# A change to a kernel

A Trainium2 kernel in Tile. Each change is traced through the code before it is run; then its result is given, and at the end why.

## The inputs

From the reference program:

~~~python
D_MODEL = 1024
BATCH = 1
SEQ = 1024
DEPTH = 1
DEC_BATCH = 1
DEC_SEQ = 32
PAST_LEN = 256
CHUNK = 64
N_META = 16
Q_BLOCK = 128
HEAD_DIM = 64
DIFF_HEADS = 4
FOX_HEADS = 8
DIFF_QK = DIFF_HEADS * 2 * HEAD_DIM
DIFF_V = DIFF_HEADS * 2 * HEAD_DIM
FOX_W = FOX_HEADS * HEAD_DIM
MIX = DIFF_V + FOX_W
SPLITS = (DIFF_QK, DIFF_QK, DIFF_V, FOX_W, FOX_W, FOX_W, FOX_HEADS, MIX)
IN_COLS = sum(SPLITS)
NORM_EPS = 1e-6
SUBLN_EPS = 1e-5
NEG = -1e30
kernel_name = "hymba_diff_fox_streaming_encoder"
_first_inputs = setup_inputs
_narrow_inputs = setup_inputs
~~~

The reference program's inputs, by name, type and shape:

~~~text
x_prompt: float32 [1, 1024, 1024]
x_sample: float32 [1, 32, 1024]
cache_diff_k: float32 [1, 1, 272, 4, 2, 64]
cache_diff_v: float32 [1, 1, 272, 4, 128]
cache_fox_k: float32 [1, 1, 272, 8, 64]
cache_fox_v: float32 [1, 1, 272, 8, 64]
cache_fox_logf: float32 [1, 1, 272, 8]
meta_tokens: float32 [16, 1024]
w_in: float32 [1, 1024, 4104]
b_forget: float32 [1, 8]
norm_g: float32 [1, 1024]
w_out: float32 [1, 1024, 1024]
lambda_q1: float32 [1, 64]
lambda_k1: float32 [1, 64]
lambda_q2: float32 [1, 64]
lambda_k2: float32 [1, 64]
subln_g: float32 [1, 128]
final_norm_g: float32 [1024]
~~~

## The kernel

This version passes the check below. Parts that the changes do not touch are left out, as marked.

~~~python
import heapq
from contextlib import ExitStack
import concourse.bass as bass
import concourse.tile as tile
from concourse import mybir
from concourse.masks import make_identity
from concourse._compat import with_exitstack
F32 = mybir.dt.float32
F32R = mybir.dt.float32r
BF16 = mybir.dt.bfloat16
F16 = mybir.dt.float16
AF = mybir.ActivationFunctionType
ALU = mybir.AluOpType
AX = mybir.AxisListType
NT = 1072
L = 272
# ... lines 17 to 27 stand in the diff
FOX_POOL = (2, 3, 5, 6, )
GATE_POOL = (1, 3, 4, )
K_POOL = (1, 2, 3, 4, 6, 7, )
# ... lines 31 to 47 left out
class Hold:
    def __init__(self, ring, size=1, top=False):
        self.ring, self.size, self.top, self.users, self.at, self.live = ring, size, top, 0, None, False
class Task:
    def __init__(self, eng, cost, fn, prio, deps, acq, use, move, spare):
        self.eng, self.cost, self.fn, self.prio, self.acq, self.move, self._spare = eng, cost, fn, prio, acq, move, spare
# ... lines 54 to 59 left out
        deps = [d for d in deps if d is not None]
# ... lines 61 to 71 left out
class Graph:
# ... lines 73 to 75 left out
        self.arena = arena
        self.spans = []
    def add(self, eng, cost, fn, prio, deps=(), acq=(), use=(), move=0.0, spare=()):
        t = Task(eng, cost, fn, prio, deps, acq, use, move, spare)
        t.seq = len(self.tasks)
        self.tasks.append(t)
        return t
# ... lines 83 to 98 left out
        spare = list(t.spare)
# ... lines 100 to 121 left out
    def order(self):
# ... lines 123 to 192 left out
        assert n == len(self.tasks), f"{len(self.tasks) - n} tasks wait forever: " + str(
# ... lines 194 to 206 left out
):
    nc = tc.nc
    pe, act, dve, pool, sp = nc.tensor, nc.scalar, nc.vector, nc.gpsimd, nc.sync
    mm = pe.matmul
# ... lines 211 to 218 stand in the diff
    def T(shape, dt, tag, bufs=1):
        return sb.tile(shape, dt, tag=tag, name=tag, bufs=bufs)
    def PSUM(tag):
        return ps.tile([128, 512], F32, tag=tag, name=tag, bufs=RINGS[tag])
    def r32(ap):
        return ap.bitcast(F32)
    def sub_r(eng, out, a, hi):
        eng.tensor_tensor(out=out, in0=a, in1=r32(hi), op=ALU.subtract)
    def c_mm(n, k=1):
        return k * max(107.0, 0.417 * n)
    def c_act(n, k=1):
        return MARGIN * k * (75.0 + 0.84 * n)
    def c_dve(n, k=1):
        return MARGIN * k * (65.0 + 1.05 * n)
    def c_ts(n):
        return MARGIN * (100.0 + 1.1 * n)
    def c_pool(n, k=1):
        return MARGIN * k * (100.0 + 2.2 * n)
    def dma(fn, prio, deps=(), acq=(), use=(), kb=128, n=1, spare=(), cost=480.0):
        t = add("sp", cost * n, fn, prio, deps, acq, use, 2.85 * kb, spare)
        t.n = n
        return t
# ... lines 241 to 253 left out
    sv_d = s_diff_v[0, 0].rearrange("t h e -> t (h e)")
    sk_f = s_fox_k[0, 0].rearrange("t h e -> t (h e)")
    sv_f = s_fox_v[0, 0].rearrange("t h e -> t (h e)")
# ... lines 257 to 262 stand in the diff
    ident = T([128, 128], F32, "ident")
    identb = T([128, 128], BF16, "identb")
    ident2b = T([32, 64], BF16, "ident2b")
    comb = T([64, 32], F32, "comb")
    comb2 = T([128, 64], F32, "comb2")
# ... lines 268 to 273 stand in the diff
    subg = T([128, 1], F32, "subg")
# ... lines 275 to 281 stand in the diff
    hTh, hTl = hT[:, 0:8], hT[:, 8:16]
    arena = T([128, ARENA], F32, "arena")
    col = [0]
    def stat(n=128):
        c = col[0]
        col[0] += 1
        return stats[:n, c:c + 1]
# ... lines 289 to 291 left out
    def A(h, n, rows=128):
        assert h.ring == "arena" and n <= h.size
        return arena[:rows, h.at:h.at + n]
    def consts():
# ... lines 296 to 336 left out
        def f5():
            lt = A(lth, 256).rearrange("p (i e) -> p i e", i=4)
            for i, v in enumerate((lambda_q1, lambda_q2, lambda_k1, lambda_k2)):
                sp.dma_start(out=lt[:, i, :], in_=v.broadcast_to([128, 64]))
            sp.dma_start(out=subg, in_=subln_g.rearrange("a p -> p a"))
            sp.dma_start(out=bfg[32:40], in_=b_forget.rearrange("a p -> p a"))
# ... lines 343 to 349 stand in the diff
            dve.tensor_tensor(out=lp, in0=lt[:, 0:2], in1=lt[:, 2:4], op=ALU.mult)
            dve.tensor_reduce(out=ls, in_=lp, axis=AX.X, op=ALU.add)
            dve.tensor_scalar(out=subg, in0=subg, scalar1=-0.4, scalar2=None, op0=ALU.mult)
        t6 = add("dve", 600, f6, 504, [t_l], [lph], [lth])
        t7 = add("act", 100, lambda: act.activation(out=le, in_=ls, func=AF.Exp), 504, [t6])
# ... lines 355 to 364 left out
    cn = {}
    lam3 = [stat() for _ in range(3)]
    def rstd_tasks(fs, cost, ss, n, bias, prio, deps, use, by=None):
        v, r0, t, r = stat(n), stat(n), stat(n), stat(n)
        def f1():
            fs()
            act.activation(out=r0, in_=ss, func=AF.Ln, scale=1.0 / 1024.0, bias=bias[:n])
            act.activation(out=r0, in_=r0, func=AF.Exp, scale=-0.5)
# ... lines 373 to 380 left out
        t1 = add("act", cost + 330, f1, prio, deps, [], use)
# ... lines 382 to 384 left out
    def x_tasks():
        gh = Hold("G")
# ... lines 387 to 397 left out
        for o, j in enumerate(XO):
# ... lines 399 to 403 left out
            def fl(j=j, xh=xh):
                if j == 8:
                    sp.dma_start(out=A(xh, 1024)[0:32], in_=xs)
                    sp.dma_start(out=A(xh, 1024)[32:48], in_=meta_tokens)
                else:
                    sp.dma_start(out=A(xh, 1024), in_=xp[128 * j:128 * j + 128])
# ... lines 410 to 413 left out
            def fs(xh=xh, n=n, ss=ss, part=part):
                act.activation(out=part(1).bitcast(BF16), in_=A(xh, 1024, n), func=AF.Square, accum_out=ss)
# ... lines 416 to 427 left out
                    def ft(half=half, xh=xh, loc=loc, n=n, m=m, pt=pt):
                        t = loc["t"] = PSUM(pt).rearrange("p (k n) -> p k n", k=m)
                        for k in range(m):
                            pe.transpose(t[:, k, :n], A(xh, 1024, n)[:, 512 * half + 128 * k:512 * half + 128 * k + 128],
                                         ident[:n, :n])
# ... lines 433 to 437 left out
                    def fl(half=half, pieces=pieces, m=m, loc=loc):
                        for a, w, c in pieces:
                            h = hTh[:, 4 * half:4 * half + m, c:c + w]
                            dve.tensor_tensor(out=hTl[:, 4 * half:4 * half + m, c:c + w], in0=loc["t"][:, :, a:a + w], in1=h,
                                              op=ALU.subtract)
# ... lines 443 to 464 left out
            for a, w, c in pieces:
                hT_ready[c] = dma(lambda a=a, w=w, c=c, wh=wh: sp.dma_start_transpose(
                    out=hT[:, :, c:c + w], in_=A16(wh, 0, 2048)[a:a + w]), pr if c < S0 else -825, [tl], [], [wh],
                    kb=5 * w, cost=1190.0)
    def hT_deps(c0, c1):
        return [t for c, t in hT_ready.items() if c0 <= c < c1]
    def w_col(kind, p):
        if kind == "g":
# ... lines 473 to 493 stand in the diff
        x = "Wg" if key[0] == "g" and key[1] < LATE else "W"
        rh, wh = Hold("raw"), Hold(x)
        loc = {}
        c = w_col(*key)
        prio = EV(prio)
        a, u = stat(), stat()
        loc["u"] = u
        def fl():
            loc["raw"] = T([128, 8, 128], F32, "raw", RINGS["raw"])
            loc["hi"] = T([128, 8, 128], F16, x + "hi", RINGS[x])
            loc["lo"] = T([128, 8, 128], F16, x + "lo", RINGS[x])
            sp.dma_start(out=loc["raw"], in_=wi[:, :, c:c + 128])
# ... lines 506 to 512 stand in the diff
                pool.tensor_scalar(out=loc["raw"], in0=loc["raw"], scalar1=sc, scalar2=1.0, op0=ALU.mult, op1=ALU.mult)
            ts = add("pool", c_ts(1024), fp, prio, [ts, cn["gs"]], [], [rh])
            th = add("act", c_act(1024), lambda: act.activation(out=loc["hi"], in_=loc["raw"], func=AF.Copy), prio, [ts],
                     [], [rh, wh])
# ... lines 517 to 520 left out
        if key[1] in W_POOL.get(key[0], ()):
# ... lines 522 to 527 left out
        to = add("dve", c_dve(1024), lambda: dve.scalar_tensor_tensor(
            out=loc["lo"], in0=loc["raw"], scalar=sc, in1=loc["hi"], op0=ALU.mult, op1=ALU.subtract),
            prio, [th], [], [rh, wh])
        w_done.append(to)
        return loc, wh, to
    V = {}
    K = {}
    Q = {}
# ... lines 536 to 542 left out
    def split_v(eng, p, dst, src):
        if p < 4:
            d = dst.rearrange("p t (x e) -> p t x e", x=2)
            eng.tensor_copy(out=d[:, :, 0], in_=src)
            sub_r(eng, d[:, :, 1], src, d[:, :, 0])
        else:
            d = dst.rearrange("p t (h x e) -> p t h x e", h=2, x=2)
            s = src.rearrange("p t (h e) -> p t h e", h=2)
# ... lines 551 to 557 stand in the diff
            slots.append((S0, 32, 9) if c0 else (0, 16, 8))
        nf = sum(1 for s in slots if s[1] == 128)
        j0 = slots[0][2]
        ph = Hold("tr")
        v = V.get(p) if kind == "v" else None
        sh = v["sh"] if v else Hold("stg")
        def ft():
            t = PSUM("tr").rearrange("p (s e) -> p s e", s=4)
            for s, (c, n, _) in enumerate(slots):
                pe.transpose(t[:n, s, :], loc["zT"][:, c - c0:c - c0 + n], ident)
            loc["nt"] = t
        tt = add("pe", 107 * len(slots), ft, prio, [tz, cn["id"]], [ph], [zh])
        def rows():
            if v:
                return v["st"][:, j0:j0 + nf], v["st"][:slots[-1][1], slots[-1][2]]
            return loc["stg"][:, 0:nf], loc["stg"][:slots[-1][1], 3]
        def fs():
            if not v:
# ... lines 576 to 584 stand in the diff
        def fo():
            sp.dma_start(out=prow[16 + 128 * j0:16 + 128 * (j0 + nf)].rearrange("(s p) e -> p s e", p=128),
                         in_=rows()[0])
            if c0 == 0:
                sp.dma_start(out=prow[0:16], in_=rows()[1])
            if c1 == NT:
                sp.dma_start(out=srow, in_=rows()[1])
        dma(fo, max(prio, 0), [ts], [], [sh], kb=64 * nf, n=2 if small else 1)
# ... lines 593 to 597 left out
    def v_tasks(p, prio):
        v = V[p]
        ts, sh, vh = v["t"], v["sh"], v["hold"]
# ... lines 601 to 603 left out
            pool.tensor_copy(out=v["new"], in_=v["st"][:32, 9])
        v["t_new"] = add("pool", 550, fw, prio, ts, [nh], [sh])
        v["nh"] = nh
        a, b, mx, sc, u = (stat() for _ in range(5))
        U[p] = u
        if p < 4:
            ug = UG[p] = stat()
        def f1():
            dve.tensor_reduce(out=a, in_=v["st"][:, 0:8].rearrange("p t e -> p (t e)"), axis=AX.X, op=ALU.max,
                              apply_absolute_value=True)
# ... lines 614 to 629 stand in the diff
            return [(dst[:, :, 128 * h:128 * h + 64], dst[:, :, 128 * h + 64:128 * h + 128], src[:, :, 64 * h:64 * h + 64])
                    for h in range(2)]
        def f4():
            v["vn"] = T([128, 8, 256], F16, "vn", RINGS["vn"])
            v["vm"] = T([48, 1, 256], F16, "vm", RINGS["vn"])
# ... lines 635 to 650 left out
    def proj_tasks(kind, p, prio, step=0.1):
        key = (kind, p)
        W, wh, tw = w_tasks(key, prio)
        groups = (GROUPS if p else GROUPS_0) if kind in "kv" else GROUPS_Q
# ... lines 655 to 664 left out
        for gi, (c0, c1) in enumerate(groups):
            n = c1 - c0
            ph = Hold("pj")
            loc = {}
            prev = [tw, begun] + hT_deps(c0, c1)
            for part in range(3):
                def f(gi=gi, part=part, c0=c0, c1=c1, loc=loc):
# ... lines 672 to 680 stand in the diff
                        mm(out, (W["hi"], W["hi"], W["lo"])[w][:, k, :], (hTh, hTl, hTh)[w][:, k, c0:c1],
                           start=i == 0, stop=i == 23)
                if kind == "q":
                    first_acq = [Q[p]["hold"][gi]]
                own = gi == 0 or kind == "q"
                acq = ([ph] + (first_acq if own else [])) if part == 0 else []
                use = [wh] + ([ph] if part else []) + (first_acq if part or not own else [])
# ... lines 688 to 690 left out
            proj_pe.append(t)
            z = lambda loc=loc, n=n: loc["pj"][:, :n]
            pr = EV(prio) + 0.001 * gi
            if kind in "kv":
# ... lines 695 to 704 stand in the diff
                    for m, (a, b) in enumerate(((0, 64), (64, 128))):
                        pool.tensor_scalar(out=K[p]["t"][m][a:b, c0:c1], in0=z()[a:b], scalar1=1.0, scalar2=1.0,
# ... lines 707 to 730 stand in the diff
                    loc["e"] = T([128, 416], F32, "ge", RINGS["ge"])
                    loc["r"] = T([128, 416], F32, "gr", RINGS["ge"])
                    act.activation(out=loc["e"][:, :n], in_=z(), func=AF.Exp, scale=u)
                def f2(n=n, loc=loc):
                    dve.tensor_scalar(out=loc["e"][:, :n], in0=loc["e"][:, :n], scalar1=1.0, scalar2=1e38,
                                      op0=ALU.add, op1=ALU.min)
                def f3(n=n, loc=loc):
# ... lines 738 to 748 left out
                t3 = add("act", c_act(n, 2), f3, pr, [t2], [], [eh])
# ... lines 750 to 752 left out
                gate_done[p, gi] = dma(lambda p=p, c0=c0, c1=c1, n=n, loc=loc: sp.dma_start(
                    out=gate_s[128 * p:128 * p + 128, c0:c1], in_=loc["e"][:, :n]), pr, [t4], [], [eh], kb=n / 2)
        if kind == "k":
            K[p]["dup"] = []
            for i in range(2):
# ... lines 758 to 774 stand in the diff
        loc = {}
        def fl():
            sp.dma_start(out=A(wh, 64).rearrange("p (k h) -> p k h", k=8), in_=wi[:, :, 3072:3080])
        tl = dma(fl, prio, [], [wh])
        wa, wu = stat(), stat()
        ta = add("dve", 140, lambda: dve.tensor_reduce(out=wa, in_=A(wh, 64), axis=AX.X, op=ALU.add,
                                                       apply_absolute_value=True), prio, [tl], [], [wh])
        wsc, ts = scale_tasks(wa, prio, [ta], [(1.0, gscale[2], wu)])
# ... lines 783 to 789 left out
        tw = add("pool", 400, fw, prio, [ts, cn["gs"]], [zh], [wh])
        tw = add("dve", 140, lambda: dve.scalar_tensor_tensor(
            out=loc["wf"][:, :, 32:40], in0=loc["raw"], scalar=wsc, in1=loc["wf"][:, :, 0:8], op0=ALU.mult,
            op1=ALU.subtract), prio, [tw], [], [zh, wh])
        last = []
        for gi, (c0, c1) in enumerate(GROUPS):
            n = c1 - c0
            ph = Hold("pj")
            def fm(c0=c0, c1=c1, n=n, gi=gi):
                pj = PSUM("pj")
                for k in range(8):
                    mm(pj[:40, :n], loc["wf"][:, k, :], hTh[:, k, c0:c1], start=k == 0, stop=False)
                    mm(pj[:40, :n], loc["wf"][:, k, :], hTl[:, k, c0:c1], start=False, stop=k == 7)
                loc[gi] = pj
# ... lines 804 to 813 left out
        ph = Hold("pj")
# ... lines 815 to 853 left out
        def fo():
            pl = p_fox_logf[0, 0]
            sp.dma_start(out=pl[16:1040].rearrange("(j p) h -> p j h", p=128), in_=lf[:, 0:8])
            sp.dma_start(out=pl[0:16], in_=lf[:16, 8])
            sp.dma_start(out=s_fox_logf[0, 0], in_=lf[:32, 9])
# ... lines 859 to 861 left out
        for part, js in enumerate(((8, 0, 1, 2), (3, 4, 5, 6), (7,))):
# ... lines 863 to 872 left out
            def fa(js=js, part=part):
                t, F = loc["F", part], A(Fh, 1040, NH)
                for i, j in enumerate(js):
                    if j == 8:
                        dve.tensor_copy(out=F[:, 0:16], in_=t[:NH, 0:16])
                    else:
                        c = 16 + 128 * j
                        dve.tensor_scalar(out=F[:, c:c + 128], in0=t[:NH, 128 * i:128 * i + 128],
                                          scalar1=F[:, c - 1:c], scalar2=None, op0=ALU.add)
# ... lines 882 to 888 stand in the diff
                b = 16 + 256 * gg
                dve.tensor_scalar(out=A(gh, n, NH), in0=F[:, :n], scalar1=F[:, b:b + 1], scalar2=None, op0=ALU.subtract)
            tg = add("dve", 65 + 0.6 * n, fg, prio, carry, [gh], [Fh])
            G_done[gg] = dma(lambda gg=gg, n=n, gh=gh: sp.dma_start(
                out=G_s[:, 1040 * gg:1040 * gg + n], in_=A(gh, n, NH)), prio, [tg], [], [gh])
        ph, FSh, GSh = Hold("pj"), Hold("arena", LS), Hold("arena", LS)
        def fm():
# ... lines 896 to 909 left out
        ts = add("dve", 1000, fs, prio, [tm], [FSh, GSh], [ph])
# ... lines 911 to 918 left out
    def bias_tasks(p, hd, gg, prio, G_done):
        h = Hold("G")
        loc = {}
        if p < 4:
            sl = 2.0 ** (-2 * (p + 1))
            eh = Hold("arena", 1040)
# ... lines 925 to 947 stand in the diff
    def meta_tile(w, nb):
        return A16(w, 2 * nb, 2 * nb + 128).rearrange("p (s c) -> p s c", c=16)
    def meta_keys(x):
        return x[:, 0:16].unsqueeze(1).broadcast_to([128, 8, 16])
    def unit_tasks(p, hd, gg, prio, bias, av):
# ... lines 953 to 956 left out
        for bi in range(2):
# ... lines 958 to 961 left out
            P = {}
            rec = {}
            for m in maps:
# ... lines 965 to 967 left out
                for ci, (a, b) in enumerate(ch):
# ... lines 969 to 983 left out
                    deps = qd + [K[p]["dup"][m], cn["c"], bt] + K[p]["lo"]
                    if ci:
                        deps.append(ts)
                    ts = add("pe", c_mm(b - a, 2) + (56 if mask else 0), fs, prio + 0.5, deps,
                             [sh] + ([ph] if ci == 0 else []), [Q[p]["hold"][0 if i < 2 else 1 if i < 5 else 2], K[p]["hold"]] + ([ph] if ci else []),
                             spare=() if ci else ([nk] if p < 4 and m == 0 else []) + [nb + 64, nb + 64])
                    new = stat()
# ... lines 991 to 998 stand in the diff
                te = add("act", c_act(nk) + 150, lambda ph=ph, nk=nk, mn=mn, sm=sm: act.activation(
                    out=A(ph, nk), in_=A(ph, nk), func=AF.Exp, scale=-1.0, bias=mn, accum_out=sm), prio + 0.4, [tr_], [], [ph])
                def fq(r=r, rk=rk, sm=sm, m=m):
                    dve.reciprocal(out=r, in_=sm)
# ... lines 1003 to 1025 left out
                def fl(nb=nb, w=w, ph=P[0], nk=nk, on_pool=on_pool):
                    x = A(ph, nk)
                    for o, h, a, b in ((nb, 0, 16, nk), (2 * nb + 16, 2 * nb, 0, 16)):
                        (pool if on_pool else dve).tensor_tensor(
                            out=A16(w, o, o + b - a), in0=x[:, a:b], in1=A16(w, h, h + b - a), op=ALU.subtract)
# ... lines 1031 to 1040 left out
                def fl(nb=nb, w=w, ph=P[m], nk=nk, rk=rec[m][2]):
                    x = A(ph, nk)
                    for o, h, a, b in ((nb, 0, 16, nk), (2 * nb + 16, 2 * nb, 0, 16)):
                        dve.scalar_tensor_tensor(out=A16(w, o, o + b - a), in0=x[:, a:b], scalar=rk, in1=A16(w, h, h + b - a),
                                                 op0=ALU.mult, op1=ALU.subtract)
# ... lines 1046 to 1055 left out
                    def fl(nb=nb, w=w, ph=P[m], nk=nk):
                        x = A(ph, nk)
                        for o, h, a, b in ((nb, 0, 16, nk), (2 * nb + 16, 2 * nb, 0, 16)):
                            pool.tensor_tensor(out=A16(w, o, o + b - a), in0=x[:, a:b], in1=A16(w, h, h + b - a),
                                               op=ALU.subtract)
# ... lines 1061 to 1099 left out
    def fin_tasks(p, get, ah, dep, n, d0, prio, u=1.0, ug=1.0):
        loc = {}
        x = "s" if n == 32 else ""
        fh, mh = Hold(x + "fin"), Hold(x + "mx")
# ... lines 1104 to 1106 left out
            def f1():
                mx = loc["mx"] = T([128, n], F32, x + "mx", RINGS[x + "mx"])
                for s in range(2):
                    act.activation(out=mx[64 * s:64 * s + 64], in_=get()[64 * s:64 * s + 64, n * s:n * s + n], func=AF.Copy)
# ... lines 1111 to 1113 left out
            def f1():
                loc["t"] = T([64, 2 * n], F32, x + "ft")
                act.activation(out=loc["t"], in_=get()[64:128, 0:2 * n], func=AF.Identity, scale=u[64:128])
# ... lines 1117 to 1125 left out
        def f1():
            loc["o"] = T([128, n], F32, x + "ft")
            loc["q"] = T([128, n], F32, x + "fs")
            act.activation(out=loc["o"], in_=get()[:, :n], func=AF.Identity, scale=ug)
            act.activation(out=loc["q"], in_=get()[:, :n], func=AF.Square, scale=u)
        t1 = add("act", c_act(n, 2), f1, prio, [dep], [fh], [ah])
        sh = Hold("sc")
        def fs():
            loc["qh"], loc["ql"] = [T([128, n], F32R, f"fq{i}") for i in range(2)]
            pool.tensor_scalar(out=loc["qh"], in0=loc["q"], scalar1=1.0, scalar2=1.0, op0=ALU.mult, op1=ALU.mult)
            sub_r(pool, loc["ql"], loc["q"], loc["qh"])
# ... lines 1137 to 1145 left out
        t2 = add("pe", 2 * c_mm(n), f2, prio, [t1, cn["c"]], [sh], [fh])
# ... lines 1147 to 1150 left out
        t3 = add("act", c_act(n, 2), f3, prio, [t2], [], [fh, sh])
# ... lines 1152 to 1162 left out
            dve.tensor_tensor(out=loc["mx"], in0=loc["o"], in1=v, op=ALU.mult)
# ... lines 1164 to 1166 left out
    def sample_tasks(p, prio, G_done):
# ... lines 1168 to 1172 left out
        def fl():
            kr = s["k"] = T([128, 3, 128], F32, "ckr")
            sp.dma_start(out=kr[:, 0:2], in_=ck[0:256, c:c + 128].rearrange("(j p) e -> p j e", p=128))
            sp.dma_start(out=kr[:16, 2], in_=ck[256:272, c:c + 128])
# ... lines 1177 to 1197 left out
        hold_k = [Hold("ksh"), Hold("ksl")]
        ph = Hold("sc")
        def ft():
            t = s["t"] = PSUM("sc")
            for j, n in ((0, 128), (1, 128), (2, 16)):
                pe.transpose(t[:, 128 * j:128 * j + n], s["k"][:n, j], ident[:n, :n])
# ... lines 1204 to 1213 left out
        th = add("act", c_act(L, 4), fh, prio, [tt], hold_k[:1], [ph])
        tl = [add("dve", c_dve(L, 2), flo, prio, [th], hold_k[1:], [ph, hold_k[0]])]
        def fvp():
            vr = s["v"]
            pool.tensor_copy(out=vr[0:32, 0], in_=v["new"])
            vs = s["vs"] = T([128, 3, 256], F32R, "vs")
# ... lines 1220 to 1222 left out
        sh, Ph = Hold("sc"), Hold("sP")
        mn, sm, r = stat(64), stat(64), stat(64)
        def fs():
# ... lines 1226 to 1232 stand in the diff
                mm(o, a, b, start=i == 0, stop=i == len(ops) - 1)
            ops = [(t[:64, 32:LS], a, b) for a, b in zip(qz, (s["h", 0], s["h", 1], s["l"]))]
# ... lines 1235 to 1241 stand in the diff
            dve.tensor_tensor_reduce(out=s["P"], in0=s["s"][:64, :LS], in1=s["g"], scale=1.0, scalar=3e38,
                                     op0=ALU.add, op1=ALU.min, accum_out=mn)
        tr_ = add("dve", c_dve(LS), fr, prio, [ts, tg], [Ph], [sh, gh])
        samp["ttr", p] = tr_
        te = add("act", c_act(LS), lambda: act.activation(out=s["P"], in_=s["P"], func=AF.Exp, scale=-1.0, bias=mn,
                                                          accum_out=sm), prio, [tr_], [], [Ph])
# ... lines 1248 to 1254 left out
        th_, hh = Hold("sc"), Hold("sph")
# ... lines 1256 to 1300 left out
    def out_tasks(prio, last_q):
        gh = Hold("G")
        loc = {}
# ... lines 1304 to 1310 left out
        parts = stats[:, a0:a0 + 8]
        uo = stat()
        def load(k, lw, pr, deps, own, use, spare=()):
            rh = Hold("raw")
            def fl():
                lw["raw"] = T([128, 8, 128], F32, "raw", RINGS["raw"]).rearrange("p k c -> p (k c)")
                sp.dma_start(out=lw["raw"], in_=wo[:, k])
            return rh, dma(fl, pr, deps, [rh] + own, use, kb=512, spare=spare)
# ... lines 1319 to 1327 left out
        ws, wparts, wholds, wloads = [], [], [], []
        wk = {}
        al = slice(0, 1024)
        for o, k in enumerate((0, 1, 2, 3, 4, 5, 6, 7)):
            lw = {}
            pr = WOUT + 10 + o
            own, use, deps, spare = [], [], [tsc], []
            if k < 4:
# ... lines 1336 to 1360 stand in the diff
                if e == "pool":
# ... lines 1362 to 1368 stand in the diff
            ws.append(t3)
            if k < 4:
                wloads.append(t1)
            wparts.append(part)
            wholds.append(h)
        for t, (c0, n, j) in enumerate([(1024, 32, 8)] + [(128 * j, 128, j) for j in range(8)]):
            pr = prio + 10 * t
            rh, bh, xh, wh = Hold("arena", 1024), Hold("arena", 1024), Hold("arena", 1024), Hold("W")
# ... lines 1377 to 1416 left out
            for half, (e0, e1) in enumerate(zip(cuts, cuts[1:])):
# ... lines 1418 to 1448 left out
                tf = add("dve", c_dve(e1 - e0), lambda half=half, o=o, n=n, xc=xc, u=u, w=e1 - e0: dve.scalar_tensor_tensor(
                    out=xc(), in0=o["pj", half][:n, 0:w], scalar=u[:n], in1=xc(), op0=ALU.mult, op1=ALU.add),
                    pr, [tp, tz], [], [ph, xh])
                def fs(half=half, xc=xc, ss=ss, n=n, jh=jh, e0=e0, e1=e1):
                    act.activation(out=A(jh, 512, n)[:, e0 // 2:e1 // 2].bitcast(BF16), in_=xc(),
                                   func=AF.Square, accum_out=ss[half])
# ... lines 1455 to 1464 left out
            for half in range(2):
# ... lines 1466 to 1474 left out
                dma(lambda xh=xh, n=n, c0=c0, j=j, cs=cs: sp.dma_start(
                    out=y_prompt[0, c0:c0 + n, cs] if j < 8 else y_sample[0, :, cs], in_=A(xh, 1024, n)[:, cs]),
                    pr, [tn], [], [xh], kb=2 * n)
    def f1():
        make_identity(nc, ident)
# ... lines 1480 to 1485 stand in the diff
        for i in range(WARM):
            mm(t[:, 0:128], ident, ident, start=True, stop=True)
    if WARM:
        add("pe", WARM * 320.0, fwm, -2000, [cn["id"]], [wmh])
# ... lines 1490 to 1493 left out
    WOUT = FILL + 200
# ... lines 1495 to 1498 left out
    G_done = None
# ... lines 1500 to 1504 left out
        av = {}
        dist = None
        for u, (hd, gg) in enumerate(units):
# ... lines 1508 to 1512 left out
    done = -1
    for idx, (kind, p) in enumerate(order):
        if kind == "f":
            G_done = forget_tasks(900)
            continue
        if kind == "g" and p >= LATE:
            proj_tasks(kind, p, FILL + 10 * (idx - p + LATE) + p - LATE, 3.0)
        else:
            proj_tasks(kind, p, FILL + 10 * idx if p or kind == "g" else FIRST[kind])
        if kind == "q":
# ... lines 1523 to 1529 stand in the diff
        for t in seq:
            t.fn()
# ... lines 1532 to 1543 left out
def kernel(**inputs):
# ... lines 1545 to 1551 left out
    for name in _INS:
        a = _np.ascontiguousarray(inputs[name])
        arrays[f"in_{name}_dram"] = a
        args.append(nc.dram_tensor(f"in_{name}_dram", a.shape, _mybir.dt.from_np(a.dtype), kind="ExternalInput").ap())
    for i, (shape, dtype) in enumerate(_OUTS):
        dt = _mybir.dt.from_np(_np.dtype(dtype))
        args.append(nc.dram_tensor(f"out_{i}_dram", shape, dt, kind="ExternalOutput").ap())
# ... lines 1559 to 1562 left out
~~~

## The check

Each version is built for the chip and then run in the instruction-level simulator with its race detector on. The run must end, and the outputs must be finite and agree with the reference within bounds. A version can fail by a data race, a semaphore race, a deadlock, NaN or inf, wrong values, a read of memory that it has not written, or a refusal by the build. The simulator fills memory that was never written with NaN and refuses most reads of bytes that still belong to an earlier tile. Tile gives a tile its slot at its first write; tiles of one tag take their slots in the order in which the code first writes them, while other ready work may be reordered; a deadlock over slots is found when the kernel is built. The race detector takes semaphore waits and drains, with what follows from them, as order. Queue order serves between TensorE's matmuls and transposes, except in the row-tile case below; on another engine it does not order a compute instruction's write after an earlier compute instruction's read, whatever the distance. It also counts as data races, when nothing orders them, two engines on one PSUM bank and 32-partition quadrant, reads included; two matmuls from different row tiles of one tiling mode into one bank and quadrant; and two Pool instructions in which different Q7 cores both read or both write the same 16 partitions, the cores being counted from each operand's start partition. A wait on an engine's compute instruction covers its earlier compute instructions. Most reads of SBUF or PSUM bytes last written under another tensor's name are refused, padding included.

## Change 1, to the kernel above

~~~diff
--- before.py
+++ after.py
@@ -17,11 +17,13 @@
 LS = 304
 NH = 8
 BIG = 1e30
+UP = 1.0 + 2.0 ** -6
+DOWN = 2.0 ** -19
 S0 = 1040
 GROUPS_0 = [(0, 144), (144, 400), (400, 656), (656, 1072)]
 GROUPS = [(0, 272), (272, 656), (656, 1072)]
 GROUPS_Q = [(16, 272), (272, 656), (656, 1072)]
-ARENA = 11752
+ARENA = 12700
 HOPS = [400.0, 300.0], [500.0, 300.0]
 LATE = 5
 DIFF_POOL = (0, 1, 2, 3, 5, 6, 7, )
@@ -211,8 +213,8 @@
     sb = ctx.enter_context(tc.tile_pool(name="sb", bufs=1))
     ps = ctx.enter_context(tc.tile_pool(name="ps", bufs=1, space=bass.MemoryType.PSUM))
     dr = ctx.enter_context(tc.tile_pool(name="dr", bufs=1, space=bass.MemoryType.DRAM))
-    RINGS = {"pj": 3, "sc": 2, "tr": 1, "av": 2, "stv": 1, "raw": 2, "W": 3, "Wg": 2, "zT": 2, "stg": 2, "vn": 2, "K": 2,
-             "Q0": 1, "Q1": 1, "Q2": 1, "ge": 2, "G": 2, "kr": 1, "vr": 1, "vs": 1, "ksh": 1, "ksl": 1, "sP": 1,
+    RINGS = {"pj": 3, "sc": 2, "tr": 1, "av": 2, "stv": 1, "raw": 2, "W": 3, "Wg": 2, "zT": 2, "stg": 2, "vn": 2, "K": 3,
+             "Q0": 2, "Q1": 2, "Q2": 2, "kq": 2, "diag": 2, "ge": 2, "G": 2, "kr": 1, "vr": 1, "vs": 1, "ksh": 1, "ksl": 1, "sP": 1,
              "sph": 1, "sX": 1, "gs": 1, "fin": 1, "sfin": 1, "mx": 2, "smx": 1, "vnew": 2}
     g = Graph(RINGS, ARENA)
     add = g.add
@@ -257,6 +259,7 @@
     mix_s = dr.tile([1024, 1056], F32, tag="mix_s", name="mix_s")
     gate_s = dr.tile([1024, NT], F32, tag="gate_s", name="gate_s")
     G_s = dr.tile([NH, 4 * 1040], F32, tag="G_s", name="G_s")
+    G_t = dr.tile([NH, 4 * 1040], F32, tag="G_t", name="G_t")
     Gs_s = dr.tile([NH, LS], F32, tag="Gs_s", name="Gs_s")
     mix_v = mix_s.rearrange("(k p) c -> p k c", p=128)
     gate_v = gate_s.rearrange("(k p) c -> p k c", p=128)
@@ -268,6 +271,7 @@
     mkb = T([128, 128], BF16, "mkb")
     tri = T([128, 128], F32, "tri")
     onesm = T([128, 128], F32, "onesm")
+    onesb = T([128, 128], BF16, "onesb")
     onesr = T([128, 128], F32R, "onesr")
     eps1 = T([128, 1], F32, "eps1")
     eps2 = T([128, 1], F32, "eps2")
@@ -275,7 +279,7 @@
     lamn = T([128, 1], F32, "lamn")
     bfg = T([40, 1], F32, "bfg")
     qz = [T([128, 64], F32R, f"qz{m}") for m in range(3)]
-    stats = T([128, 976], F32, "stats")
+    stats = T([128, 1112], F32, "stats")
     lf = T([128, 10, NH], F32, "lf")
     cl = T([128, 3, NH], F32, "cl")
     hT = T([128, 16, NT], F16, "hT")
@@ -343,7 +347,7 @@
             for j, n in ((0, 128), (1, 128), (2, 16)):
                 sp.dma_start(out=cl[:n, j], in_=cache_fox_logf[0, 0, 128 * j:128 * j + n])
         t_l = dma(f5, 503, [cn["gate"]], [lth], kb=300, n=9)
-        ls, le = [stats[:, 956 + 2 * i:958 + 2 * i] for i in range(2)]
+        ls, le = [stats[:, 1108 + 2 * i:1110 + 2 * i] for i in range(2)]
         def f6():
             lt = A(lth, 256).rearrange("p (i e) -> p i e", i=4)
             lp = A(lph, 128).rearrange("p (i e) -> p i e", i=2)
@@ -473,21 +477,29 @@
             return 3080 + 128 * p
         base = {"q": 0, "k": 512, "v": 1024}[kind]
         return base + 128 * p if p < 4 else 1536 + base + 128 * (p - 4)
+    def spread_task(col_, prio, deps):
+        dh, th = Hold("diag"), Hold("tr")
+        loc = {}
+        def fd():
+            loc["d"] = T([128, 128], BF16, "diag", RINGS["diag"])
+            pool.tensor_scalar(out=loc["d"], in0=ident, scalar1=col_, scalar2=1.0, op0=ALU.mult, op1=ALU.mult)
+        def f():
+            loc["t"] = PSUM("tr")[:, 0:128]
+            mm(loc["t"], onesb, loc["d"], start=True, stop=True)
+        td = add("pool", 260, fd, prio, list(deps) + [cn["id"]], [dh])
+        return loc, th, add("pe", 110, f, prio, [td, cn["one"]], [th], [dh])
     def scale_tasks(parts, prio, deps, outs):
         m, sc = stat(), stat()
-        def f1():
-            if parts.shape[-1] > 1:
-                dve.tensor_reduce(out=m, in_=parts, axis=AX.X, op=ALU.max)
-                pool.partition_all_reduce(m, m, 128, bass.bass_isa.ReduceOp.max)
-            else:
-                pool.partition_all_reduce(m, parts, 128, bass.bass_isa.ReduceOp.max)
+        if parts.shape[-1] > 1:
+            deps = [add("dve", 150, lambda: dve.tensor_reduce(out=m, in_=parts, axis=AX.X, op=ALU.max), prio, deps)]
+        loc, th, t1 = spread_task(m if parts.shape[-1] > 1 else parts, prio, deps)
         def f2():
-            dve.tensor_scalar(out=m, in0=m, scalar1=1e-30, scalar2=2.0 ** -15, op0=ALU.max, op1=ALU.mult)
+            dve.tensor_reduce(out=m, in_=loc["t"], axis=AX.X, op=ALU.max)
+            dve.tensor_scalar(out=m, in0=m, scalar1=1e-30, scalar2=2.0 ** -15 * UP, op0=ALU.max, op1=ALU.mult)
             dve.reciprocal(out=sc, in_=m)
             for f, c, o in outs:
                 dve.tensor_scalar(out=o, in0=m, scalar1=1.0 if c is None else c, scalar2=f, op0=ALU.mult, op1=ALU.mult)
-        t1 = add("pool", 370, f1, prio, deps)
-        return sc, add("dve", 450, f2, prio, [t1])
+        return sc, add("dve", 700, f2, prio, [t1], [], [th])
     def EV(prio):
         return prio if prio < 0 else 100.0 + 0.01 * prio
     def w_tasks(key, prio):
@@ -506,7 +518,7 @@
         tl = dma(fl, prio, [], [rh, wh], kb=512)
         ta = add("act", c_act(1024), lambda: act.activation(
             out=loc["lo"].bitcast(BF16), in_=loc["raw"], func=AF.Abs, accum_out=a), prio, [tl], [], [rh, wh])
-        f = {"v": 1.0, "k": 1.0, "q": -0.125, "g": -1.0}[key[0]]
+        f = {"v": 1.0 / DOWN, "k": 1.0 / DOWN, "q": -0.125, "g": -1.0}[key[0]]
         sc, ts = scale_tasks(a, prio, [ta], [(f, gscale[2], u)])
         if key[1] in W_FULL.get(key[0], ()):
             def fp():
@@ -551,7 +563,7 @@
             for h in range(2):
                 eng.tensor_copy(out=d[:, :, h, 0], in_=s[:, :, h])
                 sub_r(eng, d[:, :, h, 1], s[:, :, h], d[:, :, h, 0])
-    def natural(kind, p, c0, c1, loc, zh, tz, prio):
+    def natural(kind, p, c0, c1, loc, zh, tz, prio, un):
         slots = [(16 + 128 * j, 128, j) for j in range(8) if c0 <= 16 + 128 * j < c1]
         small = c0 == 0 or c1 == NT
         if small:
@@ -576,9 +588,10 @@
                 loc["stg"] = T([128, 4, 128], F32, "stg", RINGS["stg"])
             elif c0 == 0:
                 v["st"] = T([128, 10, 128], F32, "stv", RINGS["stv"])
-            act.activation(out=rows()[0], in_=loc["nt"][:, 0:nf], func=AF.Copy)
+            act.activation(out=rows()[0], in_=loc["nt"][:, 0:nf], func=AF.Identity, scale=un)
             if small:
-                act.activation(out=rows()[1], in_=loc["nt"][:slots[-1][1], nf], func=AF.Copy)
+                n = slots[-1][1]
+                act.activation(out=rows()[1], in_=loc["nt"][:n, nf], func=AF.Identity, scale=un[:n])
         ts = add("act", c_act(128 * nf) + (160 if small else 0), fs, prio, [tt] + (v["t"] if v else []),
                  [sh] if not v or c0 == 0 else [], [ph] + ([sh] if v and c0 else []))
         prow, srow = out_rows(kind, p)
@@ -614,16 +627,17 @@
             dve.tensor_reduce(out=b[:16], in_=v["st"][:16, 8], axis=AX.X, op=ALU.max, apply_absolute_value=True)
             dve.tensor_tensor(out=a[:16], in0=a[:16], in1=b[:16], op=ALU.max)
         t1 = add("dve", c_dve(1024) + 350, f1, prio, ts, [], [sh])
-        t2 = add("pool", 400, lambda: pool.partition_all_reduce(mx, a, 128, bass.bass_isa.ReduceOp.max), prio, [t1])
+        tot, th, t2 = spread_task(a, prio, [t1])
         def f3():
-            dve.tensor_scalar(out=mx, in0=mx, scalar1=1e-30, scalar2=2.0 ** -14, op0=ALU.max, op1=ALU.mult)
+            dve.tensor_reduce(out=mx, in_=tot["t"], axis=AX.X, op=ALU.max)
+            dve.tensor_scalar(out=mx, in0=mx, scalar1=1e-30, scalar2=2.0 ** -14 * UP, op0=ALU.max, op1=ALU.mult)
             dve.reciprocal(out=sc, in_=mx)
             if p < 4:
                 dve.tensor_tensor(out=u, in0=mx, in1=lam3[0], op=ALU.mult)
                 dve.tensor_tensor(out=ug, in0=u, in1=subg, op=ALU.mult)
             else:
                 dve.tensor_scalar(out=u, in0=mx, scalar1=2.0 ** -15, scalar2=None, op0=ALU.mult)
-        t3 = add("dve", 220, f3, prio, [t2, cn["lam"]])
+        t3 = add("dve", 550, f3, prio, [t2, cn["lam"]], [], [th])
         def views(dst, src):
             if p < 4:
                 return [(dst[:, :, 0:128], dst[:, :, 128:256], src)]
@@ -672,9 +686,11 @@
                     if part == 0:
                         loc["pj"] = PSUM("pj")
                         if gi == 0 and kind == "k":
-                            K[p]["t"] = [T([128, NT], F32R, f"k{i}", RINGS["K"]) for i in range(3)]
+                            kt = T([128, 3, NT], F16, "k", RINGS["K"])
+                            K[p]["t"] = [kt[:, i] for i in range(3)]
                         if kind == "q":
-                            Q[p]["t"][gi] = [T([128, c1 - c0], F32R, f"q{i}_{gi}") for i in range(2)]
+                            qt = T([128, 2, c1 - c0], F16, f"q{gi}", RINGS[f"Q{gi}"])
+                            Q[p]["t"][gi] = [qt[:, i] for i in range(2)]
                     out = loc["pj"][:, :c1 - c0]
                     for i in range(8 * part, 8 * part + 8):
                         k, w = divmod(i, 3)
@@ -695,10 +711,10 @@
                 zh = Hold("zT")
                 def fz(loc=loc, n=n, z=z):
                     loc["zT"] = T([128, 416], F32, "zT", RINGS["zT"])
-                    act.activation(out=loc["zT"][:, :n], in_=z(), func=AF.Identity, scale=W["u"])
+                    act.activation(out=loc["zT"][:, :n], in_=z(), func=AF.Copy, scale=DOWN)
                 tz = add("act", c_act(n), fz, pr, [t], [zh], [ph])
                 zT = lambda loc=loc, n=n: loc["zT"][:, :n]
-                natural(kind, p, c0, c1, loc, zh, tz, pr)
+                natural(kind, p, c0, c1, loc, zh, tz, pr, W["u"])
             u = W["u"]
             if kind == "k":
                 def fh(z=zT, c0=c0, c1=c1):
@@ -707,24 +723,55 @@
                                            op0=ALU.mult, op1=ALU.mult)
                 def fl(z=zT, c0=c0, c1=c1):
                     for m, (a, b) in enumerate(((0, 64), (64, 128))):
-                        sub_r(pool if p in K_POOL else dve, K[p]["t"][2][a:b, c0:c1], z()[a:b], K[p]["t"][m][a:b, c0:c1])
+                        (pool if p in K_POOL else dve).tensor_tensor(
+                            out=K[p]["t"][2][a:b, c0:c1], in0=z()[a:b], in1=K[p]["t"][m][a:b, c0:c1], op=ALU.subtract)
                 th = add("pool", 2 * c_ts(n), fh, pr - 0.05, [tz], [], [zh, K[p]["hold"]])
                 tl = add("pool" if p in K_POOL else "dve", c_pool(n, 2) if p in K_POOL else c_dve(n, 2), fl, pr, [th], [], [zh, K[p]["hold"]])
                 K[p]["hi"].append(th)
                 K[p]["lo"].append(tl)
+                if gi == len(groups) - 1:
+                    K[p]["qh"] = qh = Hold("kq")
+                    def fk(z=zT, c0=c0):
+                        ks = K[p]["s"] = T([128, 3, 32], F32R, "ks", RINGS["kq"])
+                        x = z()[:, S0 - c0:NT - c0]
+                        for m in range(2):
+                            for h in (m, 1 - m):
+                                act.activation(out=ks[64 * h:64 * h + 64, m], in_=x[64 * m:64 * m + 64], func=AF.Identity,
+                                               scale=W["u"][64 * m:64 * m + 64])
+                    def fkl(z=zT, c0=c0):
+                        ks = K[p]["s"]
+                        x = z()[:, S0 - c0:NT - c0]
+                        for m in range(2):
+                            r = slice(64 * m, 64 * m + 64)
+                            dve.scalar_tensor_tensor(out=ks[r, 2], in0=x[r], scalar=W["u"][r], in1=r32(ks[r, m]),
+                                                     op0=ALU.mult, op1=ALU.subtract)
+                    tks = add("act", 800, fk, pr, [tz], [qh], [zh])
+                    K[p]["sample"] = add("dve", 320, fkl, pr, [tks], [], [zh, qh])
+                    K[p]["u"] = W["u"]
             if kind == "q":
                 def fh(z=z, gi=gi):
-                    qa, qb = Q[p]["t"][gi]
-                    act.activation(out=qa[0:64], in_=z()[0:64], func=AF.Identity, scale=u[0:64])
-                    act.activation(out=qb[64:128], in_=z()[64:128], func=AF.Identity, scale=u[64:128])
+                    for m, (a, b) in enumerate(((0, 64), (64, 128))):
+                        act.activation(out=Q[p]["t"][gi][m][a:b], in_=z()[a:b], func=AF.Copy, scale=-DOWN)
                 def fl(z=z, gi=gi):
-                    qa, qb = Q[p]["t"][gi]
-                    dve.scalar_tensor_tensor(out=qa[64:128], in0=z()[0:64], scalar=u[0:64],
-                                             in1=r32(qa[0:64]), op0=ALU.mult, op1=ALU.subtract)
-                    dve.scalar_tensor_tensor(out=qb[0:64], in0=z()[64:128], scalar=u[64:128],
-                                             in1=r32(qb[64:128]), op0=ALU.mult, op1=ALU.subtract)
+                    for m, (a, b) in enumerate(((0, 64), (64, 128))):
+                        q = Q[p]["t"][gi][m]
+                        dve.scalar_tensor_tensor(out=q[64 - a:128 - a], in0=z()[a:b], scalar=-DOWN, in1=q[a:b],
+                                                 op0=ALU.mult, op1=ALU.subtract)
                 th = add("act", c_act(n, 2), fh, pr, [t], [], [ph, Q[p]["hold"][gi]])
                 Q[p]["lo"][gi] = add("dve", c_dve(n, 2), fl, pr, [th], [], [ph, Q[p]["hold"][gi]])
+                if gi == 2:
+                    Q[p]["qh"] = Hold("kq")
+                    def fs(z=z):
+                        qs = Q[p]["s"] = T([128, 2, 32], F32R, "qs", RINGS["kq"])
+                        for m, (a, b) in enumerate(((0, 64), (64, 128))):
+                            act.activation(out=qs[a:b, m], in_=z()[a:b, 384:416], func=AF.Identity, scale=u[a:b])
+                    def fsl(z=z):
+                        qs = Q[p]["s"]
+                        for m, (a, b) in enumerate(((0, 64), (64, 128))):
+                            dve.scalar_tensor_tensor(out=qs[64 - a:128 - a, m], in0=z()[a:b, 384:416], scalar=u[a:b],
+                                                     in1=r32(qs[a:b, m]), op0=ALU.mult, op1=ALU.subtract)
+                    ths = add("act", 400, fs, pr, [t], [Q[p]["qh"]], [ph])
+                    Q[p]["sample"] = add("dve", 320, fsl, pr, [ths], [], [ph, Q[p]["qh"]])
             if kind == "g":
                 eh = Hold("ge")
                 def f1(z=z, n=n, loc=loc):
@@ -758,17 +805,24 @@
                 b = 64 * i
                 a = 64 - b
                 def fd(i=i, a=a, b=b):
-                    t = r32(K[p]["t"][i])
+                    t = K[p]["t"][i]
                     sp.dma_start(out=t[a:a + 64], in_=t[b:b + 64])
-                K[p]["dup"].append(dma(fd, prio, K[p]["hi"], [], [K[p]["hold"]], kb=268))
+                K[p]["dup"].append(dma(fd, prio, K[p]["hi"], [], [K[p]["hold"]], kb=134))
         if kind == "q":
             def fq():
                 for m in range(2):
-                    q = r32(Q[p]["t"][2][m][:, 384:416])
+                    q = r32(Q[p]["s"][:, m])
                     pool.tensor_copy(out=qz[m][:, 32 * m:32 * m + 32], in_=q)
                     o = 64 * m
                     pool.tensor_copy(out=qz[2][o:o + 64, 32 * m:32 * m + 32], in_=q[o:o + 64])
-            Q[p]["z"] = add("pool", 950, fq, prio, [Q[p]["lo"][2], cn["c"], samp.get(("score", p - 1))], [], [Q[p]["hold"][2]])
+            Q[p]["z"] = add("pool", 950, fq, prio, [Q[p]["sample"], cn["c"], samp.get(("score", p - 1))], [], [Q[p]["qh"]])
+            inv, tau = stat(), stat()
+            def ft():
+                dve.scalar_tensor_tensor(out=tau, in0=W["u"], scalar=-1.0 / DOWN, in1=K[p]["u"], op0=ALU.mult, op1=ALU.mult)
+                dve.tensor_scalar(out=tau, in0=tau, scalar1=1e-20, scalar2=None, op0=ALU.max)
+                dve.reciprocal(out=inv, in_=tau)
+            Q[p]["tau"], Q[p]["inv"] = tau, inv
+            Q[p]["t_tau"] = add("dve", 470, ft, EV(prio), [tw])
     samp = {}
     def forget_tasks(prio):
         wh, zh, zth = Hold("arena", 64), Hold("arena", 160), Hold("arena", NT)
@@ -882,7 +936,7 @@
             carry = [add("dve", 800, fa, prio, [tm] + carry, [Fh] if part == 0 else [], [ph] + ([Fh] if part else []))]
         G_done = {}
         for gg in range(4):
-            n = 272 + 256 * gg
+            n = 1040
             gh = Hold("arena", n)
             def fg(gg=gg, n=n, gh=gh):
                 F = A(Fh, 1040, NH)
@@ -925,23 +979,37 @@
             def f1():
                 E = A(eh, 1040)
                 pool.iota(E, pattern=[[-1, 1040]], base=912, channel_multiplier=1, allow_small_or_imprecise_dtypes=True)
-                pool.tensor_scalar(out=E, in0=E, scalar1=sl, scalar2=1.0, op0=ALU.mult, op1=ALU.mult)
+                pool.tensor_scalar(out=E, in0=E, scalar1=Q[p]["inv"], scalar2=sl, op0=ALU.mult, op1=ALU.mult)
             def f2():
                 E = A(eh, 1040)
                 D = T([128, 1040], F32, "G", RINGS["G"])
                 dve.scalar_tensor_tensor(out=D, in0=E, scalar=-1.0, in1=E, op0=ALU.mult, op1=ALU.max)
                 loc["t"] = D
-            t1 = add("pool", 2500, f1, prio, [cn.get("bias"), cn["gate"]], [eh, h], spare=[1088, 1088])
+            t1 = add("pool", 2500, f1, prio, [cn.get("bias"), cn["gate"], Q[p]["t_tau"]], [eh, h], spare=[1088, 1088])
             t2 = add("dve", c_dve(1040), f2, prio, [t1], [], [eh, h])
             t3 = add("pool", 250, lambda: pool.memset(loc["t"][0:64, 976:1040], BIG), prio, [t2], [], [h])
             cn["bias"] = t3
             return loc, h, t3
         n = 272 + 256 * gg
-        hh = 2 * (p - 4) + hd
+        if ("G", p) not in samp:
+            gh = Hold("arena", 1040)
+            a = 2 * (p - 4)
+            def fl():
+                sp.dma_start(out=A(gh, 1040, 8), in_=G_s[a:a + 2].rearrange("h (g n) -> (h g) n", g=4))
+            def fm():
+                pool.tensor_scalar(out=A(gh, 1040, 8), in0=A(gh, 1040, 8), scalar1=Q[p]["inv"][:8], scalar2=1.0,
+                                   op0=ALU.mult, op1=ALU.mult)
+            def fo():
+                sp.dma_start(out=G_t[a:a + 2].rearrange("h (g n) -> (h g) n", g=4), in_=A(gh, 1040, 8))
+            t = dma(fl, prio - 50, [G_done[x] for x in range(4)] + [Q[p]["t_tau"]], [gh], kb=33)
+            t = add("pool", 100 + 1.1 * 1040, fm, prio - 50, [t], [], [gh])
+            samp["G", p] = dma(fo, prio - 50, [t], [], [gh], kb=33)
         def f():
             loc["t"] = T([128, 1040], F32, "G", RINGS["G"])
-            sp.dma_start(out=loc["t"][:, :n], in_=G_s[hh:hh + 1, 1040 * gg:1040 * gg + n].broadcast_to([128, n]))
-        cn["bias"] = dma(f, prio, [G_done[gg], cn["bias"]], [h], kb=n / 2)
+            c = 1040 * (4 * hd + gg)
+            sp.dma_start(out=loc["t"][:, :n], in_=G_t.rearrange("h n -> (h n)")[None, 8320 * (p - 4) + c:8320 * (p - 4) + c + n]
+                         .broadcast_to([128, n]))
+        cn["bias"] = dma(f, prio, [samp["G", p], cn["bias"]], [h], kb=n / 2)
         return loc, h, cn["bias"]
     mix_done = {}
     av7 = []
@@ -991,8 +1059,8 @@
                     def fr(a=a, b=b, i=i, m=m, loc=loc, mn=mn, new=new, ph=ph, nk=nk):
                         o = 896 - 128 * i if p < 4 else 0
                         dve.tensor_tensor_reduce(out=A(ph, nk)[:, a:b], in0=loc["s"][:, :b - a], in1=bl["t"][:, o + a:o + b],
-                                                 scale=1.0, scalar=3e38 if mn is None else mn, op0=ALU.add, op1=ALU.min,
-                                                 accum_out=new)
+                                                 scale=Q[p]["tau"], scalar=3e38 if mn is None else mn, op0=ALU.add,
+                                                 op1=ALU.min, accum_out=new)
                     tr_ = add("dve", c_dve(b - a), fr, prio + 0.5, [ts, bt] + ([tr_] if ci else []), [], [sh, ph, bh])
                     mn = new
                 sm, r, rk = stat(), stat(), stat()
@@ -1226,7 +1294,7 @@
             t = PSUM("sc")
             ops = []
             for m in range(3):
-                ops.append((t[:64, 0:32], qz[m], K[p]["t"][m][:, S0:NT]))
+                ops.append((t[:64, 0:32], qz[m], K[p]["s"][:, m]))
             if p >= 4:
                 ops.append((t[:64, 0:32], ident2b, mkb[0:32, 0:32]))
             for i, (o, a, b) in enumerate(ops):
@@ -1235,7 +1303,7 @@
             for i, (o, a, b) in enumerate(ops):
                 mm(o, a, b, start=i == 0, stop=i == len(ops) - 1)
             s["s"] = t
-        ts = add("pe", 900, fs, prio, tl + [Q[p]["z"]] + K[p]["dup"] + K[p]["lo"], [sh], hold_k + [K[p]["hold"]])
+        ts = add("pe", 900, fs, prio, tl + [Q[p]["z"], K[p]["sample"]], [sh], hold_k + [K[p]["qh"]])
         samp["score", p] = ts
         def fr():
             s["P"] = T([64, LS], F32, "sP")
@@ -1336,25 +1404,28 @@
                 own = [Hold("arena", 1024, top=True)]
                 deps.append(av7[k])
                 spare = [1088, 1088]
-            elif k < 7:
-                (own if k == 4 else use).append(wholds[4] if k > 4 else Hold("K"))
+            elif k < 6:
+                own.append(Hold("K"))
                 deps.append(K[7]["hi"][0])
+            elif k == 6:
+                own.append(Hold("vn"))
+                deps += V[7]["done"]
             else:
                 own = [Hold("stv")]
                 deps += V[7]["done"]
             h = (own + use)[0]
             def place(k=k, h=h):
-                if k == 4:
-                    wk["k"] = [T([128, NT], F32R, f"k{i}", RINGS["K"]) for i in range(3)]
                 if k < 4:
                     wk[k] = A16(h, 0, 2048)
-                elif k < 7:
-                    wk[k] = r32(wk["k"][k - 4])[:, 0:1024].bitcast(F16)
+                elif k < 6:
+                    wk[k] = T([128, 3, NT], F16, "k", RINGS["K"]).rearrange("p i n -> p (i n)")[:, 0:2048]
+                elif k == 6:
+                    wk[k] = T([128, 8, 256], F16, "vn", RINGS["vn"]).rearrange("p t e -> p (t e)")
                 else:
                     wk[k] = T([128, 10, 128], F32, "stv", RINGS["stv"]).rearrange("p t e -> p (t e)")[:, 0:1024].bitcast(F16)
             def part(x, c, k=k):
                 return wk[k][:, 1024 * x:1024 * x + 1024][:, c]
-            rh, t1 = load(k, lw, pr, deps + ([t1] if k in (5, 6) else []), own, use, spare)
+            rh, t1 = load(k, lw, pr, deps, own, use, spare)
             e = "pool" if k in WO_POOL else "act"
             def fh(lw=lw, part=part, place=place, e=e):
                 place()
@@ -1362,7 +1433,7 @@
                     pool.tensor_scalar(out=part(0, al), in0=lw["raw"], scalar1=sco, scalar2=1.0, op0=ALU.mult, op1=ALU.mult)
                 else:
                     act.activation(out=part(0, al), in_=lw["raw"], func=AF.Identity, scale=sco)
-            t2 = add(e, c_ts(1024) if e == "pool" else c_act(1024), fh, pr, [t1] + ([t2] if k in (5, 6) else []), [], [rh, h])
+            t2 = add(e, c_ts(1024) if e == "pool" else c_act(1024), fh, pr, [t1], [], [rh, h])
             t3 = add("dve", c_dve(1024), lambda lw=lw, part=part: dve.scalar_tensor_tensor(
                 out=part(1, al), in0=lw["raw"], scalar=sco, in1=part(0, al), op0=ALU.mult, op1=ALU.subtract),
                 pr, [t2], [], [rh, h])
@@ -1480,6 +1551,7 @@
         pool.memset(eps1, 1e-6)
         pool.memset(eps2, 1e-5)
     cn["id"] = add("pool", 500, f1, -1000)
+    cn["one"] = add("dve", 150, lambda: dve.memset(onesb, 1.0), -1000)
     wmh = Hold("pj")
     def fwm():
         t = PSUM("pj")
@@ -1523,7 +1595,7 @@
             last_q = Q[p]["lo"][0]
             pair_tasks(p)
     out_tasks(FILL + 10 * len(order) + 1000, last_q)
-    assert col[0] <= 976
+    assert col[0] <= 1108
     seq = g.order()
     with tc.manual_schedule():
         act.preload_act_table_set("natural_log_exp_and_others")
~~~

### Trace

1. Hunks in order.
- Constants: `UP`, `DOWN` added; arena 11752 to 12700 columns.
- Rings: K 3, Q0-2 at 2, new `kq` 2 and `diag` 2.
- DRAM `G_t`; SBUF `onesb`; stats 976 to 1112 columns; `ls`, `le` moved to 1108.
- `spread_task`: pool diagonal plus PE matmul into `tr`; replaces `partition_all_reduce` in `scale_tasks` and `v_tasks`.
- Factor for v and k is `1.0 / DOWN`; `natural` takes `un`.
- K is one F16 [128,3,NT] tile, each Q group one F16 [128,2,w] tile; F32R copies `ks`, `qs` for the sample.
- `tau`, `inv` per pair; biases multiplied by `inv`; `scale=Q[p]["tau"]` in the score reduce.
- `fg` always 1040 columns; G_s goes through the arena to G_t.
- Output weights 4 and 5 in K slots, 6 in a `vn` slot.
- `cn["one"]`; assert at 1108.

2. Space, as the kernel may be near full. Bytes per partition:
- K: 3 tags × 2 × 4288 = 25728 before; 3 × 6432 = 19296 now; minus 6432.
- Q: 2 × (256+384+416) × 4 = 8448 before; 2 bufs × 2 × 1056 × 2 = 8448 now.
- Added: arena 3792, stats 544, ks 768, qs 512, diag 512, onesb 256, together 6384.
Net is minus 48. All new sizes are multiples of 32. The total does not grow. PSUM tags are unchanged.

3. Does the new maximum come out right? `fd` writes ident × col in BF16. `mm(loc["t"], onesb, loc["d"], ...)` gives out[i,j] = sum over p of d[p,j] = col[j] in every row. `tensor_reduce` max over 128 columns is the overall max on every partition. BF16 rounding can lower it by about 2^-9, and `UP` is 1 + 2^-6, so scaled weights still stay under 2^15. `m` is written by the added DVE task before `fd` reads it. `onesb` is written by `cn["one"]`, which the matmul depends on; `ident` by `cn["id"]`. Pool reads and writes only SBUF here. Hold `tr` is acquired by the matmul and used by `f2`/`f3`, so the single bank is not retaken early. One matmul with start and stop true needs no older bits.

4. Stats. `ls`, `le` take 1108:1110 and 1110:1112, and `assert col[0] <= 1108` keeps stat columns below. New columns are `tau` and `inv`, 16 over eight pairs; `tot` is a dict. The room grows by more than that.

5. Scale of K and V. `zT = z*DOWN` and u carries 1/DOWN, so `natural` with `scale=un` gives z × old u. The small row uses `un[:n]`, matching its partitions. Closed for the cache outputs and V.

6. Scale and sign of scores. q' = -DOWN·zq, k' = DOWN·zk. tau = uq·(-1/DOWN)·uk, with uq holding -0.125, so tau is positive. tau·q'k' = uq·zq·(uk·k') = old negative score. The bias is |E|·sl·inv, and scaling the sum by tau restores |E|·sl. This needs the reduce to form (in0 + in1)·scale, with the running min after scaling; the Trainium skill does not say. The mask 1e30 × tau remains far above any score for tau near 1e-8. Both pointer scalars `tau` and `mn` are fp32, which the Trainium skill's DVE scalar-operand page requires to agree.

7. Can F16 overflow? Weights are at most 2^15; the scale of hT is in lines left out. Were the weights and hT both near 2^15, typical z would be about 32·7000·7000 = 1.6e9 and z·2^-19 about 3000, five sigma about 15000, under 65504. The residual would then be near 1, a normal F16 value. No overflow is shown.

8. Q rows. m=0: hi in 0:64, lo in `q[64 - a:128 - a]` = 64:128. m=1: hi 64:128, lo 0:64. Same placement as before. `fl` has one PSUM input. K hi goes to t[m][a:b], and the DMA fills the other half; t[2] gets both residual halves.

9. Sample copies. Last K group is (656,1072) in both lists: x = columns 384:416, 32 wide. `fk` writes rows 64h for h = m and 1-m, so ks[:,0] and ks[:,1] are full; `fkl` fills ks[0:64,2] and ks[64:128,2]. `fs`/`fsl` fill both halves of qs[:,0:2]. `fq` reads `Q[p]["s"]` after `Q[p]["sample"]`. The score matmul pairs F32R with F32R. No unwritten byte. `fs` on ACT and `fl` on DVE read the same pj bank with no graph edge; Tile serialises two engines on one bank.

10. Who orders `K[p]["u"]` before `ft`? `Q[p]["t_tau"]` depends only on [tw] of q; no edge names the K scale task. If `ft` were emitted first, it would read an unwritten column. The k projection comes earlier in build order, since `pair_tasks` follows q and needs `K[p]["dup"]`, and for p>0 its priority number is smaller. u_k is written after the abs pass, while q's tw waits for the complete hi and lo split. So `ft` lands later in any likely schedule. For p=0 the values in FIRST are left out. Open but improbable.

11. `kq` as a deadlock. Two slots serve ks and qs. K(p) takes one, Q(p) the other; the score frees ks(p), `fq` frees qs(p). If K(p+1) took the second before Q(p), Q(p) would wait forever. K(p+1) has the later priority, and could overtake, for one, when Q(p) lacks a Q slot. Q rings hold two pairs and K three: with p-2 and p-1 alive Q(p) waits, but K holds p-2, p-1, p and K(p+1) waits as well; K(p-2) and Q(p-2) free near together. Narrow, and the ordering code is left out.

12. Forget bias. `fg` for gg=0..3 writes 1040 columns; F is complete by `carry`. Load: a=2(p-4), 2 rows × 4 = 8 partitions × 1040. For p=7, hd=1, gg=3: start 24960+7280 = 32240, length 1040, end 33280 = 8 × 4160, in bounds. The load waits for all four G_done and `t_tau`; readers wait for `samp["G", p]`. `inv[:8]` matches 8 partitions.

13. Output weights. K slots offer 3216 F16 columns, 2048 used; `vn` is 8·256 = 2048. `K[7]["hi"][0]` and `V[7]["done"]` keep them behind the last real tiles. Each load acquires its own hold, so the removed `[t1]`/`[t2]` chains for 5 and 6, which guarded the shared tile, have nothing left to guard. Tile names and tags match the shapes of earlier tiles.

14. Weighing. No certain fault is found. Remaining risks: the semantics of `scale` with a pointer, the missing edge to `K[p]["u"]`, and a `kq` or arena wait in the unseen scheduler. The riskiest new access is the read of `K[p]["u"]` in `ft`, closed in practice by the wait on q's `[tw]` together with k's earlier priority. The forecast is a pass.

Verdict before the run: it passes the check (chance of passing: 70 in 100).

### Result

The version read memory that it had not written, or went out of bounds.

~~~text
RuntimeError: Attempt to read data for sbuf tensor stats_86 (id: 24) accessed memory that's uninitialized
~~~

## Trying a fix

Step 10 left this open. The message names tensor `stats_86` but no column. Most likely it is the K scale column, read by `ft` while `[tw]` covers only q's split. An explicit edge from k's own `tw` supplies the missing order; raising a priority would not guarantee it.

~~~diff
--- before.py
+++ after.py
@@ -749,4 +749,5 @@
                     K[p]["sample"] = add("dve", 320, fkl, pr, [tks], [], [zh, qh])
                     K[p]["u"] = W["u"]
+                    K[p]["t_u"] = tw
             if kind == "q":
                 def fh(z=z, gi=gi):
@@ -823,5 +824,5 @@
                 dve.reciprocal(out=inv, in_=tau)
             Q[p]["tau"], Q[p]["inv"] = tau, inv
-            Q[p]["t_tau"] = add("dve", 470, ft, EV(prio), [tw])
+            Q[p]["t_tau"] = add("dve", 470, ft, EV(prio), [tw, K[p]["t_u"]])
     samp = {}
     def forget_tasks(prio):
~~~

k's `tw` follows its scale task, so `ft` can no longer be emitted before the K scale is written. The biases already wait for `t_tau`, and their scores need k anyway, so the edge closes no cycle and takes no slot or space. It may shift the order, which could expose a `kq` or arena wait; the pointer `scale` in the score reduce and the F16 numerics are still untested. A pass remains the likelier outcome. Chance of passing: 77 in 100.

The patched version passed the check.

The pass confirms that the edge from k's `tw` to `ft` closes the fault; the patched version was not run on a chip. The patch cures it and undoes no part of the change. It orders a little more than `ft` needs: `tw` also waits for k's hi and lo split, while the column is complete at `ts`, which `w_tasks` could return as well. The pass does not show which pair failed.

## Why change 1 failed

The deciding rule comes from the code: a priority is not a dependency, and the kernel is written out by `for t in seq: t.fn()`. Semaphores inserted for the emitted program cannot fetch a value produced later in it. Before the change, the printed lines used `W["u"]` only inside its own projection, behind that projection's `tw`.

On a chip `ft` would take whatever the column held, giving a wrong `tau` and `inv`. The bias would survive their product while the scores would be scaled wrongly; the clamp at 1e-20 restores nothing. That is harm, not run on a chip.

The trace in hindsight. Step 10 found the place, then called the failure "Open but improbable" from build order, a smaller priority number for p>0, and the length of q's own weight chain. None of these orders k's `f2` before `ft`. For p=0 it conceded that the priorities were not known.

The printed code was enough to see the hole: the list `[tw]`, the read of `K[p]["u"]`, and the loop that emits tasks in `seq` order, apart from the order in which they were added. Which order came out was not printed.

Step 14 made this worse by writing "closed in practice" over a question that step 10 had left open. Step 4 counted the `stats` columns but not when each is first written.

Step 11 left a possible `kq` deadlock open on an unproved argument. The patched version keeps the same `kq` ring and holds, and it builds and runs. The bounds of step 12 recount correctly. Step 2's sentence that all new sizes are multiples of 32 is false: the arena's 12700 columns are 50800 bytes, which pad to 50816, so the padded net is minus 32 and the total still does not grow.

To carry over. When a change to a kernel with its own task graph makes one task read a value made by another task, find the writer of that value and require a dependency path from it to the reader; build order, priority and expected timing do not supply one.
